# A change to a kernel

A Trainium2 kernel in Tile for eight cores. Each change is traced through the code before it is run; then its result is given, and at the end why.

## The inputs

From the reference program:

~~~python
D_MODEL = 1024
BATCH = 1
SEQ = 4096
DEPTH = 1
D_MIX = D_MODEL
D_POOL = D_MIX // 4
POOL_WINDOWS = (2, 4, 8, 16)
N_POOL_GROUPS = len(POOL_WINDOWS)
POOL_GROUP = D_POOL // N_POOL_GROUPS
D_RWKV = D_MIX - D_POOL
HEAD_SIZE = 64
N_RWKV_HEADS = D_RWKV // HEAD_SIZE
D_DECAY_LORA = 64
D_AAA_LORA = 64
D_GATE_LORA = 128
D_RWKV_IN = 3 * D_RWKV + D_DECAY_LORA + D_AAA_LORA + D_GATE_LORA
D_IN = D_POOL + D_RWKV_IN
N_GROUPS = 4
EXPERTS_PER_GROUP = 8
N_EXPERTS = N_GROUPS * EXPERTS_PER_GROUP
TOP_K = 2
D_EXPERT = D_MODEL // 4
ROW_BLOCK = 128
LN_EPS = 1e-5
LNX_EPS = 64e-5
DEEPNORM_ALPHA = (2.0 * DEPTH) ** 0.25
DEEPNORM_BETA = (8.0 * DEPTH) ** -0.25
kernel_name = "hybrid_pool_rwkv7_hiermoe_deepnorm"
~~~

The reference program's inputs, by name, type and shape, before any split over the cores:

~~~text
x: bfloat16 [1, 4096, 1024]
w_in: bfloat16 [1, 1024, 2816]
pool_w: bfloat16 [1, 4, 64, 64]
pool_scale: bfloat16 [1, 256]
mu_shift: bfloat16 [1, 2560]
w0: bfloat16 [1, 768]
w_up: bfloat16 [1, 64, 768]
a0: bfloat16 [1, 768]
a_up: bfloat16 [1, 64, 768]
g_up: bfloat16 [1, 128, 768]
k_k: bfloat16 [1, 768]
k_a: bfloat16 [1, 768]
r_k: bfloat16 [1, 12, 64]
lnx_g: bfloat16 [1, 768]
lnx_b: bfloat16 [1, 768]
w_out: bfloat16 [1, 1024, 1024]
ln1_g: bfloat16 [1, 1024]
ln1_b: bfloat16 [1, 1024]
router_group: bfloat16 [1, 1024, 4]
router_group_b: bfloat16 [1, 4]
router_expert: bfloat16 [1, 1024, 32]
router_expert_b: bfloat16 [1, 32]
exp_gate: bfloat16 [1, 32, 1024, 256]
exp_up: bfloat16 [1, 32, 1024, 256]
exp_down: bfloat16 [1, 32, 256, 1024]
ln2_g: bfloat16 [1, 1024]
ln2_b: bfloat16 [1, 1024]
~~~

## The kernel

This version passes the check below. Parts that the changes do not touch are left out, as marked.

~~~python
import itertools
import math
from contextlib import ExitStack, contextmanager
from concourse import mybir
import concourse.bass as bass
from concourse.bass import IndirectOffsetOnAxis
from concourse.kernels.custom_comms.mesh import tile_mesh_allgather_device, tile_mesh_alltoall_device
from concourse.replica_groups import get_cc_xor_peer_info
F32 = mybir.dt.float32
BF = mybir.dt.bfloat16
I32 = mybir.dt.int32
U32 = mybir.dt.uint32
ALU = mybir.AluOpType
ACT = mybir.ActivationFunctionType
RG = [list(range(8))]
NOSYNC = mybir.DependencyInfo(mybir.DependencyClass.NoSync, mybir.DependencyReason.DATA)
T = 512
NT = 4
# ... lines 19 to 24 left out
GD = math.exp(-0.5)
# ... lines 26 to 33 left out
def kernel(tc, ins, outs):
    nc = tc.nc
    V, S, G, PE, SY = nc.vector, nc.scalar, nc.gpsimd, nc.tensor, nc.sync
# ... lines 37 to 43 left out
    def in_turn():
        if turns:
            with tc.issue_after(turns[-1]):
                yield
        else:
            yield
        for i in reversed(nc.cur_bb.bb.instructions):
            if i.engine == POOL and type(i).__name__ in QUEUED:
                turns.append(i)
                break
    def mm(o, l, r, start=True, stop=True):
        PE.matmul(o, lhsT=l, rhs=r, start=start, stop=stop)
    def act(o, i, f, bias=None, scale=None):
        kw = {}
        if bias is not None:
            kw["bias"] = bias
        if scale is not None:
            kw["scale"] = scale
        S.activation(o, i, f, **kw)
    def tt(o, a, b, op, eng=None):
        (eng or V).tensor_tensor(o, a, b, op=op)
    ctx_pools = []
    def pool(name, bufs=1, **kw):
        p = tc.tile_pool(name=name, bufs=bufs, **kw)
        ctx_pools.append(p)
        return p.__enter__()
    def close(n):
        for _ in range(n):
            ctx_pools.pop().__exit__(None, None, None)
    ps = pool("ps", bufs=2, space=bass.MemoryType.PSUM)
# ... lines 74 to 84 left out
        return ps.tile([128, 512], F32, tag=tag, bufs=BANKS[tag], name="p1")
    def p1():
        turn.append(turn.pop(0))
# ... lines 88 to 99 left out
    V.tensor_scalar(cmat[:], idp[:], -1.0 / 64.0, None, op0=ALU.add)
# ... lines 101 to 135 left out
    for b in (1, 2, 4, 8, 16, 32):
# ... lines 137 to 143 left out
        else:
            tt(t1[:], t1[:], idp[:], ALU.add)
        th = csa.tile([128, 32], BF, name=f"th{b}")
        G.tensor_copy(th[:].rearrange("p (n s) -> p n s", s=b), t1[:].rearrange("p (n w s) -> p n w s", w=2, s=b)[:, :, 0, :])
        G.tensor_copy(m[:].rearrange("p (c n) -> p c n", n=32), th[:].unsqueeze(1).to_broadcast([128, 8, 32]))
# ... lines 149 to 151 left out
    G.tensor_copy(m1Th[:].rearrange("p (c n) -> p c n", n=32),
                  t1[:].rearrange("p (n w) -> p n w", w=2)[:, :, 1].unsqueeze(1).to_broadcast([128, 8, 32]))
# ... lines 154 to 169 left out
    V.tensor_scalar(i8m[:], i8[:], -16.0, None, op0=ALU.add)
# ... lines 171 to 179 left out
    for cap in sorted({c for t_, c_, _ in WAVES for c in (c_, 128 * len(t_))}):
        segs[cap] = cst.tile([128, 4, 8], F32, name=f"seg{cap}")
        V.tensor_scalar(segs[cap][:], i8[:].unsqueeze(1).to_broadcast([128, 4, 8]), float(cap), None, op0=ALU.mult)
# ... lines 183 to 191 left out
    tt(all_[:], alf[:], alh[:], ALU.subtract)
    def bc(m, n=NCH):
        return m[:].unsqueeze(1).to_broadcast([128, n, 64])
# ... lines 195 to 197 left out
    xtok_ = [up.tile([128, 2, 1024], BF, name="xtok", tag="Xs", bufs=2) for _ in range(2)]
# ... lines 199 to 204 left out
    r0 = 0
    for nm, n in (("mu_shift", 20), ("w0", 6), ("a0", 6), ("k_k", 6), ("k_a", 6), ("lnx_g", 6), ("lnx_b", 6), ("r_k", 6), ("pool_scale", 2)):
# ... lines 207 to 209 left out
        S.dma_start(out=pblk[r0:r0 + n, :], in_=src.rearrange("(a b) -> a b", b=128))
        prow[nm] = r0
        r0 += n
# ... lines 213 to 239 left out
    V.tensor_scalar(omu[:], prm[:, 0:20], -1.0, 1.0, op0=ALU.mult, op1=ALU.add)
    omka = csa.tile([128, 6], F32, name="omka")
    V.tensor_scalar(omka[:], prm[:, prow["k_a"]:prow["k_a"] + 6], -1.0, 1.0, op0=ALU.mult, op1=ALU.add)
# ... lines 243 to 249 left out
    euler = cst.tile([128, 1], F32, name="euler")
    V.memset(euler[:], math.e)
# ... lines 252 to 279 left out
    def shifted(ft, dst, pk=None):
# ... lines 281 to 284 left out
        for hf in range(2):
            o = hf * 264
            act(zs[:, 1 + o:265 + o], pz[hf][:, 0:264], ACT.Copy, scale=prm[:, r:r + 1])
            V.scalar_tensor_tensor(dst[:, o:o + 264], pz[hf][:, 0:264], omu[:, r:r + 1], zs[:, o:o + 264], op0=ALU.mult, op1=ALU.add)
# ... lines 289 to 297 left out
    sigs.append(S.activation(gact[:], gz[:, HALO:], ACT.Sigmoid))
    sigw, siga = [], []
    for p_ in range(NP):
# ... lines 301 to 304 left out
        sigs.append(S.activation(sw[:], pw[:], ACT.Sigmoid, bias=par("w0", p_)))
        sigw.append(sw)
# ... lines 307 to 310 left out
        siga.append(a_)
    sigs.append(last_sig)
    pre = S.preload_act_table_set("natural_log_exp_and_others")
    for i in sigs:
        tc.add_manual_dep(pre.ins, i.ins.name, NOSYNC, reason="the sigmoids use the table set before")
    sets = {"pre": pre, "last": "exp", "exps": []}
    def exp(o, i, f, **kw):
        if sets["last"] == "silu":
            sets["pre"] = S.preload_act_table_set("natural_log_exp_and_others")
            tc.add_manual_dep(sets["pre"].ins, sets["silu"].ins.name, NOSYNC, reason="the Silu before uses another table set")
        i_ = S.activation(o, i, f, **kw)
        tc.add_manual_dep(i_.ins, sets["pre"].ins.name, NOSYNC, reason="uses the table set that holds both Exp and Ln")
        if sets["last"] == "silu":
            sets["exps"] = []
        sets["exps"].append(i_)
        sets["last"] = "exp"
    def silu(o, i):
        i_ = S.activation(o, i, ACT.Silu)
        if sets["last"] == "exp":
            sets["after"] = list(sets["exps"][-12:])
        for e_ in sets["after"]:
            tc.add_manual_dep(i_.ins, e_.ins.name, NOSYNC, reason="the Exp and Ln before use another table set")
# ... lines 333 to 360 left out
    def ew(p_, pew):
# ... lines 362 to 376 left out
        V.tensor_tensor_scan(cum[:], smask[:], sw[:], 0.0, op0=ALU.mult, op1=ALU.add)
        wb = fp.tile([128, NCH, C + 1], BF, name="wb", tag="wb")
        exp(wb[:, :, 1:C + 1], c3(cum[:]), ACT.Exp, scale=-GD)
        G.memset(wb[:, :, 0:1], 1.0)
        exp(dCg[p_ // GS][:, p_ % GS, :], c3(cum[:])[:, :, C - 1], ACT.Exp, scale=-GD)
        wi = ftile("wi")
        exp(wi[:], cum[:], ACT.Exp, scale=GD)
# ... lines 384 to 392 left out
        exp(lnf[:], pn[:], ACT.Ln, scale=2.0 ** 20, bias=cbias[:, 3:4])
        exp(rn[:], lnf[:], ACT.Exp, scale=-0.5, bias=cbias[:, 0:1])
# ... lines 395 to 405 left out
        V.tensor_scalar(ka[:], sa[:], par("k_a", p_), omka[:, p_:p_ + 1], op0=ALU.mult, op1=ALU.add)
# ... lines 407 to 425 left out
        V.tensor_scalar(bon[:], bon[:], par("lnx_b", p_), None, op0=ALU.add)
# ... lines 427 to 431 left out
    def chain(s, p_, g):
# ... lines 433 to 452 left out
        tt(halfv(Tm, 1, 0), cmp3(N1, 1), halfv(Tm, 1, 0), ALU.add)
        P1 = up.tile([128, 256], BF, name="P1", tag="P1", bufs=2)
        tt(cmp3(P1, 1), halfv(NT_, 1, 1), cmp3(m1Th, 1), ALU.mult)
        tt(halfv(Pm, 1, 1), cmp3(P1, 1), halfv(Pm, 1, 1), ALU.add)
        tt(NT_[:], NT_[:], bc(idp), ALU.add, G)
# ... lines 458 to 465 left out
        for li, b in enumerate((2, 4, 8, 16, 32)):
            X = Xz[b][pp]
# ... lines 468 to 526 left out
    def state_chain(ss, g):
# ... lines 528 to 530 left out
        for c in range(NCH):
# ... lines 532 to 540 left out
            tt(Xs[:, c + 1, :, :], qv, dCg[g][:, :, c:c + 1].to_broadcast([128, GS, 128]), ALU.mult)
# ... lines 542 to 568 left out
    for b in (2, 4, 8, 16, 32):
        Xz[b] = [up.tile([128, NCH, 64], BF, name=f"X{b}_{i}", bufs=1) for i in range(GS)]
        for i in range(GS):
            G.tensor_copy(Xz[b][i][:], bc(idp))
    def lockstep(gens):
        out_ = [None] * len(gens)
        live = list(range(len(gens)))
        while live:
            for i in list(live):
                try:
                    v = next(gens[i])
                    out_[i] = v if v is not None else out_[i]
                except StopIteration:
                    live.remove(i)
# ... lines 583 to 585 left out
    def ew_group(g, res):
        for i in range(GS):
            for v in ew(g * GS + i, p1 if g == 0 else (lambda: bank("pe"))):
                yield
            res.append(v)
    def chain_group(g, ss):
        gens = [chain(ss[i], g * GS + i, g) for i in range(GS)]
        while gens:
            for q_ in list(gens):
                if next(q_, 1) == 1:
                    gens.remove(q_)
            yield
    def trace(*streams):
        live = [[g_, n, 0.0] for g_, n in streams]
        while live:
            for st in list(live):
                st[2] += st[1]
                while st[2] >= 1:
                    st[2] -= 1
                    if next(st[0], 1) == 1:
                        live.remove(st)
                        break
    def zero_fill():
        V.tensor_scalar(zt[:, 0:1], RqP[1][:, 0:1], 0.0, None, op0=ALU.mult)
        for buf in [b_[i] for b_ in bufs_ for i in (0, 2)]:
            bv = buf[:].rearrange("(r p) n -> p r n", p=128)
            SY.dma_start(out=bv, in_=zt[:].unsqueeze(1).to_broadcast([128, buf.shape[0] // 128, 1024]))
# ... lines 613 to 625 left out
    V.tensor_scalar(omf[:], flag[:], -1.0, 1.0, op0=ALU.mult, op1=ALU.add)
    for j in range(2):
        V.tensor_scalar(dinv[:], cinv[:], wfull[:, j:j + 1], wfull[:, j:j + 1], op0=ALU.max, op1=ALU.subtract)
        V.tensor_scalar(winv[:, j, :], dinv[:], omf[:], wfull[:, j:j + 1], op0=ALU.mult, op1=ALU.add)
    def pooling():
        for j in range(2):
# ... lines 632 to 637 left out
            tt(s2[:, 1:], z0[:, 1:], z0[:, :TH - 1], ALU.add, G)
# ... lines 639 to 642 left out
            if j == 0:
                tt(s4[hB, 3:], s2[hB, 3:], s2[hB, 1:TH - 2], ALU.add, G)
                G.tensor_copy(s4[hA, HALO:], s2[hA, HALO:])
                fin_sum = s4
            else:
                tt(s4[:, 3:], s2[:, 3:], s2[:, 1:TH - 2], ALU.add, G)
                s8 = zp.tile([128, TH], F32, name="ps8", bufs=1)
                tt(s8[:, 7:], s4[:, 7:], s4[:, 3:TH - 4], ALU.add, G)
                fin_sum = s2
                tt(s2[hB, 15:], s8[hB, 15:], s8[hB, 7:TH - 8], ALU.add, G)
# ... lines 653 to 656 left out
            tt(db[:], dm[:], z0[:, HALO:], ALU.subtract)
# ... lines 658 to 666 left out
    for _ in range(2):
        ctx_pools.pop().__exit__(None, None, None)
# ... lines 669 to 685 left out
    def gather(g):
        gath = gp.tile([128, 8, GS * 128], BF, name=f"gath{g}")
        tile_mesh_allgather_device(tc, gath[:], pay[:, g * GS:(g + 1) * GS, :].rearrange("p a n -> p (a n)"), "R p f -> S p R f", replica_groups=RG)
        gaths.append(gath)
# ... lines 690 to 700 left out
    for q_ in range(1, 7):
        for g in range(NG):
# ... lines 703 to 706 left out
            tt(Sall[g][:, q_ + 1, :].rearrange("p (a n) -> p a n", n=64), q[:, 0:GS * 64].rearrange("p (a n) -> p a n", n=64),
               g4[g][:, q_, :, 64:128], ALU.add)
# ... lines 709 to 711 left out
    def outputs(p_):
# ... lines 713 to 726 left out
        exp(lv[:], pv[:], ACT.Ln, bias=cbias[:, 1:2])
        yield
        rs = gp.tile([128, T], BF, bufs=3, name="rs", tag="rs")
        exp(rs[:], lv[:], ACT.Exp, scale=-0.5)
        yield
        tt(t1[:], t1[:], rs[:], ALU.mult)
        tt(RqP[p_][:], t1[:], G2[p_][:], ALU.add)
        yield
    gens = [outputs(p_) for p_ in range(NP)]
    for i in range(NP + 6):
        for p_ in range(NP):
            if 0 <= i - p_ <= 6:
                next(gens[p_], None)
    gate = cst.tile([128, 8], BF, name="gate")
    G.tensor_copy(gate[:], gaths[-1][:, :, 0])
    ctx_pools.remove(wx_pool)
    for pl in reversed(ctx_pools[n_keep:]):
        pl.__exit__(None, None, None)
    ctx_pools[n_keep:] = [wx_pool]
    wp2 = pool("wp2", side="right", reuse_waits="tile")
    h = wp2.tile([128, NT, 1024], BF, name="h")
    fins = [wp2.tile([128, 7, 1, 1024], BF, name="fin0")]
    NXG = 8
    xgs = [wp2.tile([128, 1024], BF, name=f"xg{i}") for i in range(NXG)]
    wE = pool("wE", side="right", reuse_waits="tile")
    wg = wE.tile([128, 4, 8, 512], BF, name="wg")
    wd = wE.tile([128, 4, 2, 1024], BF, name="wd")
    wo_ = []
    for j in range(4):
        w_ = wtp.tile([128, 8, 256], BF, name="wt", tag="wt", bufs=4)
        wv = w_[:].rearrange("p k n -> p (k n)").rearrange("p (k n) -> p k n", n=1024)
        SY.dma_start(out=wv, in_=ins["w_out"][0].rearrange("(k p) n -> p k n", p=128)[:, 2 * j:2 * j + 2, :])
        wo_.append(wv)
    mixT = [poolT[:, 0, :], poolT[:, 1, :]] + [RqP[i][:] for i in range(6)]
    G.tensor_copy(wg[:, :, 0, 0:512:256], gate[:].rearrange("p (a b) -> p a b", b=2))
    G.tensor_copy(wd[:, :, 0, 0:1], gate[:, 0:4].unsqueeze(2))
    for xx in range(4):
        e = pid + 8 * xx
        SY.dma_start(out=wg[:, xx, :, 0:256], in_=ins["exp_gate"][0, bass.ds(e, 1)].rearrange("o (k p) n -> p (o k) n", p=128))
        SY.dma_start(out=wg[:, xx, :, 256:512], in_=ins["exp_up"][0, bass.ds(e, 1)].rearrange("o (k p) n -> p (o k) n", p=128))
        SY.dma_start(out=wd[:, xx, :, :], in_=ins["exp_down"][0, bass.ds(e, 1)].rearrange("o (k p) n -> p (o k) n", p=128))
    def layernorm(src, dst, gi, short=False, pool=False):
        mv = lp.tile([128, 2], F32, name="mv")
        st = lp.tile([128, 2, 6], F32, name="st", bufs=4)
        rs = lp.tile([128, 2], F32, name="rsd")
        t0 = lp.tile([128, 1024], BF, name="lt0")
        halves = [slice(i * 512, (i + 1) * 512) for i in range(2)]
        for i in range(2):
            V.bn_stats(st[:, i, :], src[i][:])
        V.bn_aggr(mv[:], st[:])
        yield
        if short:
            for i, c_ in enumerate(halves):
                V.scalar_tensor_tensor(t0[:, c_], src[i][:], mv[:, 0:1], lng[:, gi, c_], op0=ALU.subtract, op1=ALU.mult)
# ... lines 781 to 786 stand in the diff
        if short:
            for c_ in halves:
                V.scalar_tensor_tensor(dst[:, c_], t0[:, c_], rs[:, 0:1], lng[:, gi + 1, c_], op0=ALU.mult, op1=ALU.add)
            return
        V.scalar_tensor_tensor(rs[:, 1:2], mv[:, 0:1], -1.0, rs[:, 0:1], op0=ALU.mult, op1=ALU.mult)
        for i, c_ in enumerate(halves):
            act(t0[:, c_], src[i][:], ACT.Identity, scale=rs[:, 0:1], bias=rs[:, 1:2])
        yield
        tt(t0[:], t0[:], lng[:, gi, :], ALU.mult)
        tt(dst, t0[:], lng[:, gi + 1, :], ALU.add)
    lp = pool("lp", side="right", bufs=2, reuse_waits="tile")
    for t_ in xgs:
        G.memset(t_[:].bitcast(F32), 0.0)
    qw = {}
    queue = {}
    @contextmanager
    def turn_of(*engines):
        with ExitStack() as st:
            for e in engines:
                if e in queue:
                    st.enter_context(tc.issue_after(queue[e]))
            yield
        for e in engines:
            queue[e] = next(i for i in reversed(nc.cur_bb.bb.instructions) if i.engine == e)
    def run(gen):
        for _ in gen:
            pass
    PE_, DVE_ = mybir.EngineType.PE, mybir.EngineType.DVE
    def pe_turn():
        return turn_of(PE_)
    def wout(a):
        tag = ("one", "one", "sc", "one")[a]
        qw[a] = q = [bank(tag), bank(tag)]
        for hf in range(2):
            xs = xt2[:, a, hf * 512:(hf + 1) * 512]
            mm(q[hf][:], alh[:], xs, start=True, stop=False)
            yield
            mm(q[hf][:], all_[:], xs, start=False, stop=False)
            yield
            for k in range(8):
                mm(q[hf][:], mixT[k][:, a * 128:(a + 1) * 128], wo_[k // 2][:, k % 2, hf * 512:(hf + 1) * 512], start=False, stop=(k == 7))
                yield
    def some(gen, n=None):
        with pe_turn():
            for _ in itertools.islice(gen, n):
                pass
    def ln1(a):
        gen = layernorm(qw[a], h[:, a, :], 0, short=(a == 0))
        for _ in range(3):
            with turn_of(DVE_):
                next(gen, None)
            yield
    AX = mybir.AxisListType.X
    class Route:
        def __init__(self, waves):
            self.waves = waves
            self.tiles = [a for w in waves for a in w.tiles]
            self.w = "r%d" % waves[0].w
            n = len(self.tiles)
            self.lg = self.rc("lg", [n, 40])
            o = 0
            for w in waves:
                w.route, w.o = self, o
                o += w.nt
        def rc(self, nm, shape, dt=F32):
            return wp2.tile([128] + shape, dt, name=f"{nm}_{self.w}")
        def turned(self, a):
            self.hT = lp.tile([128, 8, 128], BF, name="hT")
            q = bank("pe")
            qb = q[:].bitcast(BF)
            for k in range(8):
                PE.transpose(qb[:, k * 128:(k + 1) * 128], h[:, a, k * 128:(k + 1) * 128], ident[:])
            for hf in range(2):
                o, i = self.hT[:, 4 * hf:4 * hf + 4, :].rearrange("p k t -> p (k t)"), qb[:, hf * 512:(hf + 1) * 512]
                if hf and a == 0:
                    V.tensor_copy(o, i)
                else:
                    act(o, i, ACT.Copy)
        def logits(self, a):
            ql = bank("pe")
            for k in range(8):
                mm(ql[:, 0:40], self.hT[:, k, :], rt[:, k, :], start=(k == 0), stop=(k == 7))
            tt(self.lg[:, a - self.tiles[0], :], ql[:, 0:40], rbias[:], ALU.add)
        def choose(self):
            rc, lg, n = self.rc, self.lg, len(self.tiles)
            nw = len(self.waves)
            def top8(vals, nm):
                mx = rc(nm + "top", [n, 8])
                ix = rc(nm + "topi", [n, 8], U32)
                for a in range(n):
                    V.max(mx[:, a, :], vals[:, a, :])
                for a in range(n):
                    V.max_index(ix[:, a, :], mx[:, a, :], vals[:, a, :])
                return mx, ix
            gmx, gix = top8(lg[:, :, 0:8], "g")
            yield
            gsel = gix[:, :, 0:1].to_broadcast([128, n, 4])
# ... lines 884 to 893 stand in the diff
            em, eix = top8(es[:], "e")
# ... lines 895 to 902 stand in the diff
            self.chosen = gmk, o8, Ms
            self.tops = lg[:, :, 0:4], gmx, em, eix
        def place(self):
            rc, n = self.rc, len(self.tiles)
            nw = len(self.waves)
            gmk, o8, Ms = self.chosen
            eix = self.tops[3]
            Mf = Ms[:].rearrange("p i a g e -> p i a (g e)")
            q = bank("pe")
            qp = q[:].rearrange("p (a e) -> p a e", e=32)
            for wi, w in enumerate(self.waves):
                for a in range(w.nt):
                    mm(qp[:, n + wi, :], ones[:], Mf[:, 0, w.o + a, :], start=(a == 0), stop=(a == w.nt - 1))
            for w in self.waves:
                own = range(w.o, w.o + w.nt)
                for a in own:
                    for k, a2 in enumerate(own):
                        mm(qp[:, a, :], ones[:], Mf[:, 1, a2, :], start=(k == 0), stop=False)
                        if a2 < a:
                            mm(qp[:, a, :], ones[:], Mf[:, 0, a2, :], start=False, stop=False)
                    mm(qp[:, a, :], tri[:], Mf[:, 0, a, :], start=False, stop=True)
            cnt = rc("cnt", [nw, 32])
            V.tensor_copy(cnt[:], qp[:, n:n + nw, :])
            self.call = rc("call", [8, nw, 32])
            tile_mesh_allgather_device(tc, self.call[:].rearrange("p r w e -> p r (w e)"), cnt[:].rearrange("p w e -> p (w e)"),
                                       "R p f -> S p R f", replica_groups=RG, stream=self.w)
            oh = rc("oh", [n, 2, 4, 8])
            for j in range(2):
                tt(oh[:, :, j], gmk[:].unsqueeze(3).to_broadcast([128, n, 4, 8]), o8[:, :, j, :].unsqueeze(2).to_broadcast([128, n, 4, 8]), ALU.mult)
            self.dcr = dcr = rc("dcr", [n, 2])
            V.tensor_copy(dcr[:], eix[:, :, 0:2])
            self.pos = pos = rc("pos", [n, 2])
            jk = rc("jk", [n, 2, 32])
            tt(jk[:], oh[:].rearrange("p a j g e -> p a j (g e)"), qp[:, 0:n, :].unsqueeze(2).to_broadcast([128, n, 2, 32]), ALU.mult)
            V.reduce_sum(pos[:], jk[:], axis=AX)
            self.idx = rc("idx", [n, 2], U32)
            over = rc("over", [n, 2])
            dcap = rc("dcap", [n, 2])
            for w in self.waves:
                o = slice(w.o, w.o + w.nt)
                V.tensor_scalar(over[:, o, :], pos[:, o, :], float(w.cap), BIG, op0=ALU.is_ge, op1=ALU.mult)
                V.scalar_tensor_tensor(dcap[:, o, :], dcr[:, o, :], float(w.cap), pos[:, o, :], op0=ALU.mult, op1=ALU.add)
            self.placed = V.tensor_tensor(self.idx[:], dcap[:], over[:], op=ALU.add)
# ... lines 946 to 969 stand in the diff
            self.tiles, self.cap, self.nb = WAVES[w]
            self.nt = len(self.tiles)
            self.capf, self.nbf = 128 * self.nt, 8 * self.nt + 4
            self.bufs = bufs_[w]
            self.cc = {}
            self.parts = ((1, 2, 3), (4, 5), (6, 7)) if w == len(WAVES) - 1 else (tuple(range(1, 8)),)
        def rc(self, nm, shape, dt=F32):
            return wp2.tile([128] + shape, dt, name=f"{nm}_{self.w}")
        @property
        def call(self):
            return self.route.call[:, :, self.route.waves.index(self), :]
        def row(self, tab, i, j):
            return tab[:, self.o + i, j:j + 1]
        def scatter_rows(self, idx, bufs, n):
            sent = []
            for i, a in enumerate(self.tiles):
                for j in range(2):
                    scatter(sent, bufs[0], self.row(idx, i, j), h[:, a, :], n)
        def exchange(self, bufs):
            tile_mesh_alltoall_device(tc, bufs[1][:].flatten(), bufs[0][:].flatten(), "R (S c) -> S (R c)", replica_groups=RG, stream=self.w)
        def receiver(self, cap, nb, pre):
            rc = lambda nm, shape, dt=F32: self.rc(pre + nm, shape, dt)
            inc = rc("inc", [8, 5])
# ... lines 993 to 1003 stand in the diff
            ci = rc("ci", [4, 8])
            V.tensor_tensor_scan(ci[:].rearrange("p x s -> p (x s)"), mk8[:], cT[:].rearrange("p x s -> p (x s)"), 0.0, op0=ALU.mult, op1=ALU.add)
# ... lines 1006 to 1026 stand in the diff
            rix = rc("rix", [nb])
            for b0 in range(0, nb, 8):
                m = min(8, nb - b0)
                b3 = lp.tile([128, 8, 36], F32, name="big3", bufs=1)
# ... lines 1031 to 1047 stand in the diff
            pr = rc("pr", [8, 8])
            V.reduce_sum(pr[:], call.rearrange("p r (x c) -> p r c x", c=8), axis=AX)
            pmx = rc("pmx", [2])
            V.tensor_reduce(pmx[:, 0:1], pr[:].rearrange("p r c -> p (r c)"), op=ALU.max, axis=AX)
            et = rc("et", [32])
            V.reduce_sum(et[:], call.rearrange("p r e -> p e r"), axis=AX)
            eti = rc("eti", [32], I32)
            V.tensor_scalar(eti[:], et[:], 127.0, None, op0=ALU.add)
            V.tensor_scalar(eti[:], eti[:], 7, None, op0=ALU.arith_shift_right)
            V.tensor_copy(et[:], eti[:])
            eb = rc("eb", [8])
            V.reduce_sum(eb[:], et[:].rearrange("p (x c) -> p c x", c=8), axis=AX)
            V.tensor_reduce(pmx[:, 1:2], eb[:], op=ALU.max, axis=AX)
            self.fl = fl = rc("fl", [2])
            V.tensor_scalar(fl[:, 0:1], pmx[:, 0:1], float(self.cap), None, op0=ALU.is_gt)
            V.tensor_scalar(fl[:, 1:2], pmx[:, 1:2], float(self.nb), None, op0=ALU.is_gt)
            tt(fl[:, 0:1], fl[:, 0:1], fl[:, 1:2], ALU.max)
        def give_back(self, bufs):
            tile_mesh_alltoall_device(tc, bufs[3][:].flatten(), bufs[2][:].flatten(), "R (S c) -> S (R c)", replica_groups=RG, stream=self.w)
        def collect(self, idx, bufs, n):
            for i in range(self.nt):
                for j in range(2):
                    G.indirect_dma_start(out=self.yj[:, i, j, :], out_offset=None, in_=bufs[3][:],
                                         in_offset=IndirectOffsetOnAxis(ap=self.row(idx, i, j), axis=0), bounds_check=n - 1, oob_is_err=False)
        def combine(self, i):
            a = self.tiles[i]
            q = [bank("sc"), bank("sc")]
            for hf in range(2):
                mm(q[hf][:], alh[:], h[:, a, hf * 512:(hf + 1) * 512], start=True, stop=False)
                mm(q[hf][:], all_[:], h[:, a, hf * 512:(hf + 1) * 512], start=False, stop=False)
            for j in range(2):
                dg = lp.tile([128, 128], BF, name=f"dg{j}")
                V.tensor_scalar(dg[:], ident[:], self.row(self.route.wgt, i, j), None, op0=ALU.mult)
                for hf in range(2):
                    mm(q[hf][:], dg[:], self.yj[:, i, j, hf * 512:(hf + 1) * 512], start=False, stop=(j == 1))
            return layernorm(q, xt2[:, a, :], 2, short=True, pool=True)
        def send(self, path, i):
            fin = fins[self.w]
            with tc.collective(replica_groups=RG, shared_outs=[fin[:, :, i, :]], sems=len(self.parts), stream=(path, self.w, i)) as cc:
                self.cc[i] = cc
                for arm in tc.SwitchCoreId([POOL], n=128):
                    rank = arm.logical % 8
                    if rank == 0:
                        cc.wait_entry_barrier(synchronizes=[fin[:, :, i, :]])
                        continue
                    pi_ = get_cc_xor_peer_info(arm.logical, rank)
                    part = next(j for j, p_ in enumerate(self.parts) if rank in p_)
                    cc.remote_dma(fin[:, rank - 1, i, :], xt2[:, self.tiles[i], :], remote_sem=cc.sems[part], pid=pi_.peer_pid,
                                  routing_id=pi_.peer_routing_id, dma_engine_mask=pi_.peer_dma_mask)
        def write(self, i):
            fin, cc, a = fins[self.w], self.cc[i], self.tiles[i]
            for arm in tc.SwitchCoreId([POOL, mybir.EngineType.SP], n=128):
                if arm.logical % 8 == 0:
                    for j, part in enumerate(self.parts):
                        inc = sum(bin(get_cc_xor_peer_info(arm.logical + r, r).peer_dma_mask).count("1") for r in part)
                        cc.wait_inc(cc.sems[j], inc, acquire=[fin[:, part[0] - 1:part[-1], i, :]])
                        for r in part:
                            SY.dma_start(out=out[0, r * T + a * 128:r * T + (a + 1) * 128, :], in_=fin[:, r - 1, i, :])
            SY.dma_start(out=out[0, a * 128:(a + 1) * 128, :], in_=xt2[:, a, :])
    def scatter(done, buf, rows, src, n):
        i = G.indirect_dma_start(out=buf[:], out_offset=IndirectOffsetOnAxis(ap=rows, axis=0),
                                 in_=src, in_offset=None, bounds_check=n - 1, oob_is_err=False)
        for d in done:
            tc.declare_no_dep(i.ins, d.ins, reason="the scatters write disjoint rows")
        done.append(i)
    waves = [Wave(w) for w in range(len(WAVES))]
    w0, w1, w2 = waves
    r0, r1, r2 = Route([w0]), Route([w1]), Route([w2])
    def send_rows(w):
        with in_turn():
            w.scatter_rows(w.route.idx, w.bufs, 8 * w.cap)
    def exchange(w):
        with in_turn():
            w.exchange(w.bufs)
    def turned(r, a):
        with turn_of(PE_):
            r.turned(a)
    def logits(r, a):
        with turn_of(PE_, DVE_):
            r.logits(a)
    def place(r):
        with turn_of(PE_, DVE_):
            r.place()
    wo = [wout(a) for a in range(NT)]
    some(wo[0])
    lns = [ln1(a) for a in range(NT)]
    run(lns[0])
    some(wo[1], 16)
    with turn_of(PE_, DVE_):
        r0.turned(0)
    some(wo[1])
    logits(r0, 0)
    with turn_of(DVE_):
        run(r0.choose())
    next(lns[1])
    some(wo[2], 11)
    place(r0)
    next(lns[1])
    send_rows(w0)
    exchange(w0)
    some(wo[2])
    next(lns[2])
    next(lns[1])
    some(wo[3], 12)
# ... lines 1152 to 1175 stand in the diff
    ep = pool("ep", bufs=2, reuse_waits="tile")
    fins += [ep.tile([128, 7, w.nt, 1024], BF, name=f"fin{w.w}", bufs=1) for w in (w1, w2)]
    for w in (w0, w1):
        w.yj = ep.tile([128, w.nt, 2, 1024], BF, name=f"yj{w.w}", bufs=1)
    w2.yj = w0.yj
    def block_in(xg):
        q = p1()
        qb = q[:].bitcast(BF)
        for k in range(8):
            PE.transpose(qb[:, k * 128:(k + 1) * 128], xg[:, k * 128:(k + 1) * 128], ident[:])
        xgT = ep.tile([128, 8, 128], BF, name="xgT", bufs=3)
        V.tensor_copy(xgT[:].rearrange("p k t -> p (k t)"), qb)
        return xgT
    def block_up(xgT, xv):
        q = p1()
        for k in range(8):
            mm(q[:], xgT[:, k, :], wg[:, bass.ds(xv, 1), k, :].rearrange("p o n -> p (o n)"), start=(k == 0), stop=(k == 7))
        sl = ep.tile([128, 256], BF, name="sl")
        silu(sl[:], q[:, 0:256])
        hd = ep.tile([128, 256], BF, name="hd")
        tt(hd[:], q[:, 256:512], sl[:], ALU.mult)
        return hd
    def block_turn(hd):
        q = p1()
        qb = q[:].bitcast(BF)
        for k in range(2):
            PE.transpose(qb[:, k * 128:(k + 1) * 128], hd[:, k * 128:(k + 1) * 128], ident[:])
        hdT = ep.tile([128, 256], BF, name="hdT")
        act(hdT[:], qb[:, 0:256], ACT.Copy)
        return hdT
    def block_down(hdT, xv, yo):
        for hf in range(2):
            q = p1()
            for k in range(2):
                mm(q[:], hdT[:, k * 128:(k + 1) * 128],
                   wd[:, bass.ds(xv, 1), k, hf * 512:(hf + 1) * 512].rearrange("p o n -> p (o n)"), start=(k == 0), stop=(k == 1))
            if hf == 0:
                act(yo[:, 0:512], q[:], ACT.Copy)
            else:
# ... lines 1215 to 1226 stand in the diff
            b, src, dest, tabs, n, done = blocks[i]
            while not tabs:
                slot()
            with in_turn():
                G.indirect_dma_start(out=xgs[i % NXG][:], out_offset=None, in_=src[:],
                                     in_offset=IndirectOffsetOnAxis(ap=tabs[0][0][:, b:b + 1], axis=0), bounds_check=n - 1, oob_is_err=False)
        nf = 0
        ins_, ups = {}, {}
        nblk = len(blocks)
        for i in range(-1, nblk + 1):
            while nf < min(ahead(i), nblk):
                fetch(nf)
                nf += 1
            if i + 1 < nblk:
                with turn_of(PE_, DVE_):
                    ins_[i + 1] = block_in(xgs[(i + 1) % NXG])
            slot()
            if i >= 1:
                hd, xv_ = ups.pop(i - 1)
                with pe_turn():
                    hdT = block_turn(hd)
            for f in mid.get(i, ()):
                f()
            if 0 <= i < nblk:
                xv = PE.value_load(blocks[i][3][0][1][0:1, blocks[i][0]:blocks[i][0] + 1], min_val=0, max_val=3)
                with turn_of(PE_, DVE_):
                    ups[i] = (block_up(ins_.pop(i), xv), xv)
            slot()
            if i >= 1:
                b, src, dest, tabs, n, done = blocks[i - 1]
                yo = ep.tile([128, 1024], BF, name="yo", bufs=4)
                with turn_of(PE_, DVE_):
                    block_down(hdT, xv_, yo)
                slot()
                with in_turn():
                    scatter(done, dest, tabs[0][0][:, b:b + 1], yo[:], n)
            for f in then.get(i, ()):
                f()
    tabs = [[w0.table], [], []]
    blocks = []
    for w in waves:
        done = []
        blocks += [(b, w.bufs[1], w.bufs[2], tabs[w.w], 8 * w.cap, done) for b in range(w.nb)]
    def listing(w):
        yield from w.receiver(w.cap, w.nb, "f")
        tabs[w.w].append(w.table)
    def flags():
        for w in waves:
            w.overflow()
    def give_back(w):
        with in_turn():
            w.give_back(w.bufs)
    def collect(w):
        with in_turn():
# ... lines 1281 to 1297 stand in the diff
            w.send("fast", i)
    def do(f, *args):
        return lambda: f(*args)
    def clear():
        with in_turn():
            for w in (w0, w1):
# ... lines 1304 to 1339 stand in the diff
    fli = wp2.tile([128, 1], I32, name="fli")
    for w in (w1, w2):
        tt(w0.fl[:, 0:1], w0.fl[:, 0:1], w.fl[:, 0:1], ALU.max)
    V.tensor_copy(fli[:], w0.fl[:, 0:1])
    flv = nc.values_load(fli[0:1, 0:1], min_val=0, max_val=1)
    turns.clear()
    queue.clear()
    with tc.If(flv > 0):
        for w in waves:
            n = 8 * w.capf
            full = [nc.dram_tensor(f"{nm}{w.w}", [n, 1024], BF) for nm in ("snd_f", "rcv_f", "ret_f", "back_f")]
            V.memset(xgs[0][:].bitcast(F32), 0.0)
            for buf in (full[0], full[2]):
                for i in range(n // 128):
                    SY.dma_start(out=buf[i * 128:(i + 1) * 128, :], in_=xgs[0][:])
            r = w.route
            idx2 = w.rc("idx2", [len(r.tiles), 2], U32)
            V.scalar_tensor_tensor(idx2[:], r.dcr[:], float(w.capf), r.pos[:], op0=ALU.mult, op1=ALU.add)
            w.scatter_rows(idx2, full, n)
            w.exchange(full)
            run(w.receiver(w.capf, w.nbf, "s"))
            tab = [w.table]
            done = []
            expert_blocks([(b, full[1], full[2], tab, n, done) for b in range(w.nbf)], lambda i: i + 3, {}, {})
            w.give_back(full)
            w.collect(idx2, full, n)
            for i in range(w.nt):
                run(w.combine(i))
                w.send("full", i)
                w.write(i)
    for pl in reversed(ctx_pools):
        pl.__exit__(None, None, None)
~~~

## The check

Each version is built for the chip and then run in the instruction-level simulator with its race detector on. The run must end, and the outputs must be finite and agree with the reference within bounds. A version can fail by a data race, a semaphore race, a deadlock, NaN or inf, wrong values, a read of memory that it has not written, or a refusal by the build. The simulator fills memory that was never written with NaN and refuses most reads of bytes that still belong to an earlier tile. Tile gives a tile its slot at its first write; tiles of one tag take their slots in the order in which the code first writes them, while other ready work may be reordered; a deadlock over slots is found when the kernel is built. The race detector takes semaphore waits and drains, with what follows from them, as order. Queue order serves between TensorE's matmuls and transposes, except in the row-tile case below; on another engine it does not order a compute instruction's write after an earlier compute instruction's read, whatever the distance. It also counts as data races, when nothing orders them, two engines on one PSUM bank and 32-partition quadrant, reads included; two matmuls from different row tiles of one tiling mode into one bank and quadrant; and two Pool instructions in which different Q7 cores both read or both write the same 16 partitions, the cores being counted from each operand's start partition. A wait on an engine's compute instruction covers its earlier compute instructions. Most reads of SBUF or PSUM bytes last written under another tensor's name are refused, padding included.

## Change 1, to the kernel above

~~~diff
--- before.py
+++ after.py
@@ -781,6 +781,8 @@
         if pool:
             G.tensor_scalar(rs[:, 1:2], mv[:, 1:2], LN_EPS, None, op0=ALU.add)
             G.tensor_tensor(rs[:, 0:1], rs[:, 1:2], mhalf[:], op=ALU.pow)
+            yield
+            yield
         else:
             exp(rs[:, 0:1], mv[:, 1:2], ACT.Ln, bias=cbias[:, 2:3])
             exp(rs[:, 0:1], rs[:, 0:1], ACT.Exp, scale=-0.5)
@@ -884,10 +886,13 @@
             i4 = i8[:, 0:4].unsqueeze(1).to_broadcast([128, n, 4])
             gmk = rc("gmk", [n, 4])
             tt(gmk[:], i4, gsel, ALU.is_equal)
+            yield
             el4 = rc("el4", [n, 4, 8])
             tt(el4[:], lg[:, :, 8:40].rearrange("p a (g e) -> p a g e", e=8), gmk[:].unsqueeze(3).to_broadcast([128, n, 4, 8]), ALU.mult)
+            yield
             gab = rc("gab", [n, 4])
             tt(gab[:], i4, gsel, ALU.is_gt)
+            yield
             es = rc("es", [n, 8])
             V.reduce_sum(es[:], el4[:].rearrange("p a g e -> p a e g"), axis=AX)
             yield
@@ -895,8 +900,10 @@
             yield
             o8 = rc("o8", [n, 2, 8])
             tt(o8[:], i8[:].unsqueeze(1).unsqueeze(1).to_broadcast([128, n, 2, 8]), eix[:, :, 0:2].unsqueeze(3).to_broadcast([128, n, 2, 8]), ALU.is_equal)
+            yield
             o8s = rc("o8s", [n, 8])
             tt(o8s[:], o8[:, :, 0, :], o8[:, :, 1, :], ALU.add)
+            yield
             Ms = rc("Ms", [2, n, 4, 8], BF)
             for i_, m_ in enumerate((gmk, gab)):
                 self.counted = V.tensor_tensor(Ms[:, i_], m_[:].unsqueeze(3).to_broadcast([128, n, 4, 8]), o8s[:].unsqueeze(2).to_broadcast([128, n, 4, 8]), op=ALU.mult)
@@ -946,24 +953,23 @@
         def weights(self, pool=False):
             rc, n = self.rc, len(self.tiles)
             gl, gmx, em, _ = self.tops
-            def power(o):
-                if pool:
-                    G.tensor_tensor(o, euler[:].unsqueeze(1).to_broadcast(list(o.shape)), o, op=ALU.pow)
-                else:
-                    exp(o, o, ACT.Exp)
-            ge = rc("ge", [n, 4])
-            tt(ge[:], gl, gmx[:, :, 0:1].to_broadcast([128, n, 4]), ALU.subtract)
-            power(ge[:])
+            gx = rc("gx", [n, 5])
+            tt(gx[:, :, 0:4], gl, gmx[:, :, 0:1].to_broadcast([128, n, 4]), ALU.subtract)
+            tt(gx[:, :, 4:5], em[:, :, 1:2], em[:, :, 0:1], ALU.subtract)
+            yield
+            if pool:
+                G.tensor_tensor(gx[:], euler[:].unsqueeze(1).to_broadcast([128, n, 5]), gx[:], op=ALU.pow)
+                for _ in range(4):
+                    yield
+            else:
+                exp(gx[:], gx[:], ACT.Exp)
             gs = rc("gs", [n, 1])
-            V.reduce_sum(gs[:], ge[:], axis=AX)
-            ex = rc("ex", [n, 1])
-            tt(ex[:], em[:, :, 1:2], em[:, :, 0:1], ALU.subtract)
-            power(ex[:])
+            V.reduce_sum(gs[:], gx[:, :, 0:4], axis=AX)
             den = rc("den", [n, 1])
-            V.scalar_tensor_tensor(den[:], ex[:], 1.0, gs[:], op0=ALU.add, op1=ALU.mult)
+            V.scalar_tensor_tensor(den[:], gx[:, :, 4:5], 1.0, gs[:], op0=ALU.add, op1=ALU.mult)
             self.wgt = wgt = rc("wgt", [n, 2])
             V.reciprocal(wgt[:, :, 0:1], den[:])
-            tt(wgt[:, :, 1:2], wgt[:, :, 0:1], ex[:], ALU.mult)
+            tt(wgt[:, :, 1:2], wgt[:, :, 0:1], gx[:, :, 4:5], ALU.mult)
     class Wave:
         def __init__(self, w):
             self.w = w
@@ -993,11 +999,15 @@
             V.memset(inc[:, :, 0:1], 0.0)
             cm = rc("cm", [8, 4])
             V.tensor_copy(cm[:].unsqueeze(3), self.call.rearrange("p r (x c) -> p r x c", c=8)[:, :, :, bass.ds(pid, 1)])
+            yield
             cs_ = rc("cs_", [32])
             V.tensor_tensor_scan(cs_[:], mk4[:], cm[:].rearrange("p s x -> p (s x)"), 0.0, op0=ALU.mult, op1=ALU.add)
+            yield
             V.tensor_scalar(inc[:, :, 1:5], cs_[:].rearrange("p (s x) -> p s x", x=4), float(cap), None, op0=ALU.min)
+            yield
             cT = rc("cT", [4, 8])
             tt(cT[:], inc[:, :, 1:5].rearrange("p s x -> p x s"), inc[:, :, 0:4].rearrange("p s x -> p x s"), ALU.subtract)
+            yield
             fa = rc("fa", [4, 8])
             tt(fa[:], inc[:, :, 0:4].rearrange("p s x -> p x s"), segs[cap][:], ALU.add)
             yield
@@ -1006,21 +1016,27 @@
             yield
             nbi = rc("nbi", [4], I32)
             V.tensor_scalar(nbi[:], ci[:, :, 7], 127.0, None, op0=ALU.add)
+            yield
             V.tensor_scalar(nbi[:], nbi[:], 7, 7, op0=ALU.arith_shift_right, op1=ALU.logical_shift_left)
+            yield
             nbf = rc("nbf", [4])
             V.tensor_copy(nbf[:], nbi[:])
+            yield
             pst = rc("pst", [5])
             V.memset(pst[:, 0:1], 0.0)
             V.tensor_tensor_scan(pst[:, 1:5], on8[:, 0:4], nbf[:], 0.0, op0=ALU.mult, op1=ALU.add)
             yield
             vst = rc("vst", [4, 9])
             tt(vst[:, :, 1:9], ci[:], pst[:, 0:4].unsqueeze(2).to_broadcast([128, 4, 8]), ALU.add)
+            yield
             V.tensor_copy(vst[:, :, 0], pst[:, 0:4])
+            yield
             ff = rc("ff", [37])
             V.memset(ff[:], BIG)
             V.memset(ff[:, 0:1], 0.0)
             f9 = ff[:, 1:37].rearrange("p (x s) -> p x s", s=9)
             tt(f9[:, :, 0:8], fa[:], vst[:, :, 0:8], ALU.subtract)
+            yield
             dF = rc("dF", [36])
             tt(dF[:], ff[:, 1:37], ff[:, 0:36], ALU.subtract)
             yield
@@ -1031,17 +1047,23 @@
                 big3 = b3[:, 0:m, :]
                 tt(big3, vst[:].rearrange("p x s -> p (x s)").unsqueeze(1).to_broadcast([128, m, 36]),
                    vb[:, b0:b0 + m].unsqueeze(2).to_broadcast([128, m, 36]), ALU.is_le)
+                yield
                 tt(big3, big3, dF[:].unsqueeze(1).to_broadcast([128, m, 36]), ALU.mult)
+                yield
                 V.reduce_sum(rix[:, b0:b0 + m], big3, axis=AX)
+                yield
             rixi = rc("rixi", [nb], U32)
             tt(rixi[:], rix[:], vb[:, 0:nb], ALU.add)
             yield
             xb = rc("xb", [nb])
             V.tensor_scalar(xb[:], vb[:, 0:nb], pst[:, 1:2], None, op0=ALU.is_ge)
+            yield
             for xx in range(2, 4):
                 V.scalar_tensor_tensor(xb[:], vb[:, 0:nb], pst[:, xx:xx + 1], xb[:], op0=ALU.is_ge, op1=ALU.add)
+                yield
             xbi = rc("xbi", [nb], I32)
             V.tensor_copy(xbi[:], xb[:])
+            yield
             self.table = rixi, xbi
         def overflow(self):
             rc, call = self.rc, self.call
@@ -1152,24 +1174,28 @@
     turned(r1, 1)
     some(wo[3], 4)
     rec = w0.receiver(w0.cap, w0.nb, "f")
-    def some_more(gen):
-        with turn_of(DVE_):
-            next(gen, None)
-    some_more(rec)
+    def some_more(gen, n):
+        for _ in range(n if gen else 0):
+            with turn_of(DVE_):
+                if next(gen, queue) is queue:
+                    return None
+        return gen
     next(lns[2])
-    with turn_of(DVE_):
-        run(rec)
+    some_more(rec, 5)
     next(lns[2])
+    some_more(rec, 4)
     logits(r1, 1)
     some(wo[3])
     turned(r1, 2)
+    some_more(rec, 6)
+    logits(r1, 2)
+    ch = r1.choose()
+    while rec or ch:
+        rec = some_more(rec, 1)
+        ch = some_more(ch, 1)
     next(lns[3])
-    logits(r1, 2)
     next(lns[3])
-    ch = r1.choose()
-    some_more(ch)
-    some_more(ch)
-    r0.weights()
+    run(r0.weights())
     for p_ in (wtp_pool, big_pool, csa_pool):
         ctx_pools.remove(p_)
         p_.__exit__(None, None, None)
@@ -1215,12 +1241,14 @@
                 V.tensor_copy(yo[:, 512:1024], q[:])
     between = []
     def slot():
-        if between:
-            with turn_of(DVE_), in_turn():
-                if next(between[0], queue) is queue:
-                    between.pop(0)
-    def finish(gen):
-        while gen in between:
+        for item in between[:2]:
+            for _ in range(item[1]):
+                with turn_of(DVE_), in_turn():
+                    if next(item[0], queue) is queue:
+                        between.remove(item)
+                        break
+    def all_done():
+        while between:
             slot()
     def expert_blocks(blocks, ahead, mid, then):
         def fetch(i):
@@ -1281,17 +1309,13 @@
             w.collect(w.route.idx, w.bufs, 8 * w.cap)
     def combine(w, i=0):
         with in_turn(), pe_turn():
-            between.append(w.combine(i))
-    def all_done():
-        while between:
-            slot()
+            between.append((w.combine(i), 1))
     def choose(r):
-        between.append(r.choose())
+        between.append((r.choose(), 3))
     def listed(w):
-        between.append(listing(w))
+        between.append((listing(w), 4))
     def weigh(r):
-        with in_turn():
-            r.weights(pool=True)
+        between.append((r.weights(pool=True), 1))
     def send(w, i=0):
         all_done()
         with in_turn():
@@ -1304,36 +1328,36 @@
                 G.memset(w.yj[:].rearrange("p a j n -> p (a j n)").bitcast(F32), 0.0)
     e0 = w0.nb
     e1 = e0 + w1.nb
-    mid = {-1: [lambda: some_more(ch), lambda: some_more(ch)], 0: [do(place, r1), do(listed, w1)]}
+    mid = {0: [do(place, r1), do(listed, w1)]}
     then = {}
     for i, fs in (
         (-1, [clear]),
-        (0, [do(send_rows, w1)]),
-        (1, [do(exchange, w1), lambda: next(lns[3])]),
+        (0, [do(send_rows, w1), do(exchange, w1)]),
+        (1, [lambda: next(lns[3])]),
         (2, [do(turned, r2, 3)]),
         (3, [do(logits, r2, 3), do(choose, r2)]),
         (5, [all_done, do(place, r2), do(listed, w2)]),
         (6, [do(send_rows, w2)]),
-        (8, [do(exchange, w2)]),
+        (8, [do(exchange, w2), do(weigh, r1)]),
         (9, [flags]),
-        (10, [do(weigh, r1)]),
         (11, [do(weigh, r2)]),
         (e0, [do(give_back, w0)]),
         (e0 + 2, [do(collect, w0)]),
         (e0 + 4, [do(combine, w0)]),
-        (e0 + 5, [do(send, w0), do(w0.write, 0)]),
+        (e0 + 6, [do(send, w0), do(w0.write, 0)]),
         (e1, [do(give_back, w1)]),
         (e1 + 2, [do(collect, w1)]),
-        (e1 + 3, [do(combine, w1, 0)]),
-        (e1 + 4, [do(send, w1, 0), do(w1.write, 0), do(combine, w1, 1)]),
     ):
         then.setdefault(i, []).extend(fs)
     turn[:] = ["one", "pe", "one", "one", "pe", "one"]
     expert_blocks(blocks, lambda i: e0 if i < 3 else min(i + 6, e1) if i < 10 else i + 6, mid, then)
+    combine(w1, 0)
+    combine(w1, 1)
     give_back(w2)
     collect(w2)
-    send(w1, 1)
-    w1.write(1)
+    for i in range(2):
+        send(w1, i)
+        w1.write(i)
     combine(w2)
     send(w2)
     w2.write(0)
~~~

### Trace

1. The hunks, in order.
   - `layernorm`: two `yield`s after the Pool `pow` (tags `mv`, `st`, `rsd`, `lt0` in `lp`).
   - `choose`: five `yield`s.
   - `weights`: becomes a generator, with `ge` and `ex` merged into `gx` [n, 5].
   - `receiver`: many `yield`s, including three per pass around `big3` (one buffer).
   - Prologue: `some_more(gen, n)`, with `rec` interleaved with `r1.choose()`.
   - `slot`: steps up to two entries of `between`, each by its own count; `finish` goes and `all_done` moves.
   - `combine`, `choose`, `listed`, `weigh`: append pairs.
   - Schedule: the exchange moves to 0, `weigh` r1 to 8, send of w0 to `e0 + 6`. Both combines of w1 move after the blocks, back to back, and their sends follow `collect(w2)`.

2. `gx`. `tt(gx[:, :, 0:4], ...)` and `tt(gx[:, :, 4:5], ...)` write all five columns before either power. The Pool form takes two [128, n, 5] SBUF operands, with `euler` filled by `V.memset(euler[:], math.e)`. `den`, `gs` and `wgt` read only written columns. `run(r0.weights())` drains the non-pool form, so `r0.wgt` exists before `combine(w0)`. Closed by the two `tt` lines.

3. The prologue. Is the receiver's table complete before use? `some_more(rec, 5)`, `(rec, 4)` and `(rec, 6)` advance it, then `while rec or ch:` steps both until `next(gen, queue) is queue` returns None. A None generator gives `range(0)` and stays None. `tabs = [[w0.table], [], []]` comes later. `choose` for r1 starts after `logits(r1, 1)` and `logits(r1, 2)`. `turned(r1, 2)` follows the third `next(lns[2])`: one was printed before the diff and two are inside it. `place(r1)` at mid 0 finds `self.chosen` set. Closed by the `while` loop.

4. Can `big3` with one buffer be held by two receivers at once? `rec` ends in the prologue. `listed(w1)` starts at 0, and `all_done` at 5 precedes `listed(w2)`. One receiver is therefore live at a time, and inside it each `big3` is read by `reduce_sum` before the next pass. Closed by the `(5, [all_done, ...])` entry.

5. `slot`. `for item in between[:2]` runs over a copy, so `between.remove(item)` followed by `break` is safe. `while not tabs: slot()` needs `between` to be non-empty. `listed(w1)` enters at mid 0 and `listed(w2)` at 5. Whether a fetch for w1 is asked for earlier depends on `ahead`, which gives at most `e0` for i < 3, so only w0 blocks are fetched until then. Closed by `e0 if i < 3`.

6. `weigh` for r1 at 8 and for r2 at 11 enter `between`. A trip calls `slot()` twice in all cases and a third time when a block goes down, and `weights` has five yields. Any leftovers are drained by `all_done` in `send(w0)` at `e0 + 6`, or by later slots. `route.wgt` of w1 is read when `combine(w1, 0)` is traced, after `expert_blocks` ends. Closed by that position.

7. The two combines of w1. `w.combine(i)` is not a generator. It traces the matmuls at once and returns the layernorm generator. The new lines are `combine(w1, 0)` then `combine(w1, 1)`, with no `all_done` between them. Each takes `q = [bank("sc"), bank("sc")]`, so four tiles of tag `sc` are written before any read of the first pair is traced. Before the change, `send(w1, 0)` stood between the combines and its `all_done()` emptied `between` first. How many banks has `sc`?

8. The line that defines `BANKS` is left out. PSUM has eight banks per partition, as the Trainium skill's PSUM page states, and each [128, 512] F32 tile fills one. The printed rotation `["one", "pe", "one", "one", "pe", "one"]` draws four `one` and two `pe` per round, and `wout` gives two `one` tiles to each of several row tiles. That fits four `one`, two `pe` and two `sc`, eight in all. Four `sc` would leave only four banks for the whole block pipeline. The count two is an inference, not a printed constant.

9. The trace order with two `sc` slots, by hand. Call the pairs q0 (tile 1) and q1 (tile 2).
   - PE: matmuls into q0, then matmuls into q1. The first write of q1 needs a slot, hence the release of q0 after all its readers.
   - `send(w1, 0)` calls `all_done`, then `slot`, with both items at count 1.
   - First `slot`: item 0 issues `V.bn_stats(st[:, i, :], src[i][:])` on q0, `V.bn_aggr`, and yields. Item 1 issues `bn_stats` on q1 and `bn_aggr`, and yields.
   - Second `slot`: item 0 issues `V.scalar_tensor_tensor(t0[:, c_], src[i][:], ...)`, the last read of q0.
   
   Each step is inside `turn_of(DVE_)`, whose `tc.issue_after(queue[e])` puts its VectorE instructions behind the last one of the step before. The second read of q0 is therefore queued behind `bn_aggr` of item 1.

10. Does this close a cycle? `bn_aggr` of item 1 needs `bn_stats` on q1, which needs the matmuls into q1. Those need the slots of q0, which are released only after `scalar_tensor_tensor` on q0. That instruction is ordered after `bn_aggr` of item 1. Nothing breaks the loop: the order edge holds whatever the scheduler picks, and the matmuls' slots follow trace order within the tag. With two or three `sc` slots this is a cycle over slots, found at build. With four there is none.

11. Would another resource fail earlier? The `lp` tags `mv`, `rsd`, `lt0`, `dg0` and `dg1` have two buffers and `st` has four, so two open layernorms fit. `collect(w2)` writes `w0.yj`, whose reader `combine(w0)` traced its matmuls at `e0 + 4`, so Tile orders that write. `combine(w2)` comes after `send(w1, 1)`, whose `all_done` finds an empty list. `combine(w0)` at `e0 + 4` is alone as a combine in `between`. In the `If` arm, `run(w.combine(i))` drains each one at once.

12. Weighing. The other hunks close on printed lines. The two open combines form a cycle unless `sc` has four banks, and the printed rotation speaks for two. The forecast is a slot deadlock found at build, with the left-out `BANKS` line as the remaining doubt.

Verdict before the run: it deadlocks (chance of passing: 19 in 100).

### Result

The version deadlocked.

~~~text
concourse.bass_interp.DeadlockException: Deadlock detected!
Tile p1_7808 (needed by I-7810, InstMatmult from kernel.py::55) is waiting for a slot of tag 'sc' of pool 'ps' (bufs=2); all of that tag's slots are held by p1_7794, p1_7795.
If the tiles on a line above must be live at the same time, raise bufs= for their tag or give some of them another tag.
Core 0, ins I-7811, InstMatmult from kernel.py::55 deadlocked waiting for instruction I-7810, InstMatmult from kernel.py::55 to start in instruction I-7811
Core 0, ins I-7812, InstMatmult from kernel.py::55 deadlocked waiting for instruction I-7810, InstMatmult from kernel.py::55 to start in instruction I-7812
Core 0, ins I-7821, InstMatmult from kernel.py::55 deadlocked waiting for instruction I-7810, InstMatmult from concourse/kernels/
~~~

## Trying a fix

Steps 9 and 10 found it. The message supplies the missing count: `sc` has bufs=2, held by `p1_7794` and `p1_7795`, likely q0, while `I-7810` wants `p1_7808`, likely in q1. The last reads of q0 must be traced before `combine(w1, 1)`; two `slot()` calls supply that.

~~~diff
--- before.py
+++ after.py
@@ -1353,4 +1353,6 @@
     expert_blocks(blocks, lambda i: e0 if i < 3 else min(i + 6, e1) if i < 10 else i + 6, mid, then)
     combine(w1, 0)
+    slot()
+    slot()
     combine(w1, 1)
     give_back(w2)
~~~

The `all_done` in `send(w0)` has emptied `between`, so the two slots trace `bn_stats` and then both reads into `t0` for the first pair before the second pair is written. Both banks can then be released without anything from the second combine, and its remaining steps may still interleave. Two open layernorms fit the two `lp` buffers. The remaining risk is a separate fault, in the prologue or the exchanges, that the build-time deadlock hid. Chance of passing: 85 in 100.

The patched version passed the check.

The pass confirms that tracing both reads of the first pair before `combine(w1, 1)` cures the fault; the patched version was not run on a chip. The two `slot()` calls keep both combines after the blocks and leave their last steps free to interleave. The patch gives up the alternation of their first two steps. Tracing the reads before `combine(w1, 1)`, as the try asks, is sufficient but more than is needed: with two slots it is enough that they are not ordered behind a reader of the second pair. The other hunks passed only together, so none is proven alone. No other printed place leaves two combines open.

## Why change 1 failed

The rule comes from `combine` and `slot`: where the tag has too few slots for both pairs, a pair of PSUM tiles may be followed by the next pair only if the last read of a tile whose slot is waited for is not ordered behind a reader of the tile that waits. Between these two combines, waiting for a slot is harmless without that edge. Before the change, `send(w1, 0)` with its `all_done()` stood before `combine(w1, 1)` and protected these lines.

On a chip. The build stops while the instructions are being ordered, so no program exists and nothing reaches a chip.

The trace in hindsight. The forecast was right, and by the real cause. Steps 7, 9 and 10 decided it. The result settles the doubt of steps 8 and 12: `sc` has bufs=2, which step 8 inferred from the rotation because the `BANKS` line is left out.

Step 6 says "A trip calls `slot()` twice in all cases"; `while not tabs: slot()` and an `all_done` among the entries of `then` can add calls. Nothing turns on it. The case of three slots in step 10 follows by the same argument, because the second tile of q1 would lack a slot, but it was not run. Step 11 found no second fault, and the pass of the patched version shows none.

To carry over. When generators that read PSUM tiles are deferred and stepped in turn under forced engine order, count the tiles of the tag open at once against its slots. Where they outnumber the slots, check that the last read of a tile whose slot is waited for is not queued behind a reader of the tile that waits.
